# A change to a kernel

A Trainium2 kernel in raw Bass. Each change is traced through the code before it is run; then its result is given, and at the end why.

## The inputs

From the reference program:

~~~python
D_MODEL = 1024
BATCH = 1
SEQ = 512
DEPTH = 2
RG_WIDTH = 1024
RG_BLOCKS = 16
RG_BLOCK_DIM = RG_WIDTH // RG_BLOCKS
CONV_WIDTH = 4
RG_C = 8.0
SB_HEADS = 8
SB_HEAD_DIM = 64
SB_WIDTH = SB_HEADS * SB_HEAD_DIM
FOX_HEADS = 8
FOX_HEAD_DIM = 64
FOX_WIDTH = FOX_HEADS * FOX_HEAD_DIM
N_BRANCHES = 3
D_FF = 2816
Q_BLOCK = 128
N_SUBLAYERS = 3
EPS = 1e-6
IN_SIZES = (RG_WIDTH, RG_WIDTH, 3 * SB_WIDTH, 3 * FOX_WIDTH, FOX_HEADS, N_BRANCHES * D_MODEL)
N_IN = sum(IN_SIZES)
kernel_name = "hybrid_rglru_stickbreak_fox_macaron_adaln"
_drawn_inputs = setup_inputs
def setup_inputs(seed: int = 0) -> dict:
    key = jax.random.key(seed)
    ks = jax.random.split(key, 32)
    f32 = jnp.float32
    L, D = DEPTH, D_MODEL
    def nrm(k, shape, fan_in, mult=1.0):
        return jax.random.normal(k, shape, f32) * (mult * fan_in ** -0.5)
    def gain(k, shape):
        return 1.0 + 0.01 * jax.random.normal(k, shape, f32)
    def small(k, shape):
        return 0.01 * jax.random.normal(k, shape, f32)
    a_c = jax.random.uniform(ks[12], (L, RG_WIDTH), f32, 0.9, 0.999)
    a = a_c ** (1.0 / RG_C)
    rg_lam = jnp.log(a) - jnp.log1p(-a)
    return {
        "x": jax.random.normal(ks[0], (BATCH, SEQ, D), f32),
        "c": jax.random.normal(ks[1], (BATCH, D), f32),
        "ffn1_norm": gain(ks[2], (L, D)),
        "ffn1_w1": nrm(ks[3], (L, D, D_FF), D),
        "ffn1_w3": nrm(ks[4], (L, D, D_FF), D),
        "ffn1_w2": nrm(ks[5], (L, D_FF, D), D_FF),
        "mix_norm": gain(ks[6], (L, D)),
        "w_in": nrm(ks[7], (L, D, N_IN), D),
        "conv_w": nrm(ks[8], (L, CONV_WIDTH, RG_WIDTH), CONV_WIDTH),
        "conv_b": small(ks[9], (L, RG_WIDTH)),
        "rg_wa": nrm(ks[10], (L, RG_BLOCKS, RG_BLOCK_DIM, RG_BLOCK_DIM), RG_BLOCK_DIM),
        "rg_ba": small(ks[11], (L, RG_WIDTH)),
        "rg_wx": nrm(ks[13], (L, RG_BLOCKS, RG_BLOCK_DIM, RG_BLOCK_DIM), RG_BLOCK_DIM),
        "rg_bx": small(ks[14], (L, RG_WIDTH)),
        "rg_lam": rg_lam,
        "fox_bf": jax.random.uniform(ks[15], (L, FOX_HEADS), f32, 2.0, 5.0),
        "merge_b": small(ks[16], (L, N_BRANCHES * D)),
        "w_rg": nrm(ks[17], (L, RG_WIDTH, D), RG_WIDTH),
        "w_sb": nrm(ks[18], (L, SB_WIDTH, D), SB_WIDTH),
        "w_fox": nrm(ks[19], (L, FOX_WIDTH, D), FOX_WIDTH),
        "w_o": nrm(ks[20], (L, D, D), D),
        "ffn2_norm": gain(ks[21], (L, D)),
        "ffn2_w1": nrm(ks[22], (L, D, D_FF), D),
        "ffn2_w3": nrm(ks[23], (L, D, D_FF), D),
        "ffn2_w2": nrm(ks[24], (L, D_FF, D), D_FF),
        "ada_w": nrm(ks[25], (L, D, N_SUBLAYERS * 3 * D), D, 0.1),
        "ada_b": small(ks[26], (L, N_SUBLAYERS * 3 * D)),
        "final_norm": gain(ks[27], (D,)),
        "final_ada_w": nrm(ks[28], (D, 2 * D), D, 0.1),
        "final_ada_b": small(ks[29], (2 * D,)),
    }
def setup_inputs(seed=0):
    import zlib
    import numpy as np
    out = dict(_drawn_inputs(seed))
    spreads = {}
    factors = {'ffn1_norm': 8.0,
     'mix_norm': 7.141,
     'rg_ba': 40.046,
     'rg_bx': 32.16,
     'merge_b': 25.251,
     'ffn2_norm': 27.759,
     'final_norm': 39.027,
     'final_ada_b': 4.052,
     'conv_b': 5.665}
    for name, (base, spread) in spreads.items():
        noise = np.random.default_rng([zlib.crc32(name.encode()), seed]).standard_normal(out[name].shape)
        drawn = base * np.exp(spread * noise) if base else spread * noise
        out[name] = __import__('jax').numpy.asarray(drawn.astype(out[name].dtype))
    for name, factor in factors.items():
        out[name] = (out[name] * factor).astype(out[name].dtype)
    return out
~~~

## The kernel

This version passes the check below. Parts that the changes do not touch are left out, as marked.

~~~python
from contextlib import ExitStack
import concourse.bass as bass
from concourse import mybir
F32 = mybir.dt.float32
F32R = mybir.dt.float32r
ALU = mybir.AluOpType
ACT = mybir.ActivationFunctionType
AX = mybir.AxisListType
P = 128
D = 1024
T = 512
DEPTH = 2
DFF = 2816
KD = D // P
KF = DFF // P
UB = 8
# ... lines 17 to 19 left out
TT = T // P
EPS = 1e-6
HALF = (slice(0, T // 2), slice(T // 2, T))
NEG = -(2.0 ** 100)
FFN_UNITS = 2 * KF + KF * KD // UB
U_FFN = (0, FFN_UNITS + 88)
U_RG = FFN_UNITS
U_QKV = U_RG + 3 * KD
U_TAIL = U_QKV + 3 * PAIRS + KD
U_WO = U_TAIL + 3 * KD
UNITS = 2 * FFN_UNITS + 88
AHEAD = 3
RAW, RING = 2, 4
# ... lines 33 to 47 left out
V_CONVW = 96
V_CONVB, V_BA, V_BX, V_LAM = 128, 136, 144, 152
V_MERGEB = 160
# ... lines 51 to 56 left out
SB_ORDER = (1, 2, 0)
PART = [slice(512, NS), slice(0, 512)]
INSIDE = [n for n in range(KD) if (n + 1) * KF % UB]
# ... lines 60 to 71 stand in the diff
            return ctx.enter_context(nc.sbuf_tensor(name, shape, dt))
        def sig(name, per_layer=0, before=0):
            return Signal(ctx.enter_context(nc.semaphore(name)), per_layer, before)
        x = sb("x", [P, KD, T])
        h_hi = sb("h_hi", [P, KD, T], F32R)
        h_lo = sb("h_lo", [P, KD, T], F32R)
        raw = [sb(f"raw{i}", [P, UB, P]) for i in range(RAW)]
        w_hi = [sb(f"w_hi{i}", [P, UB, P], F32R) for i in range(RING)]
        w_lo = [sb(f"w_lo{i}", [P, UB, P], F32R) for i in range(RING)]
# ... lines 81 to 107 left out
        def at(name, offset, shape, dt=F32):
            size = 4
            for s in shape[1:]:
                size *= s
            assert offset + size <= ARENA, (name, offset + size)
            return nc.alloc_sbuf_tensor_at(name, shape, dt, offset=base + offset)
# ... lines 114 to 116 left out
        tmp = [at(f"tmp{i}", 98304 + 2048 * i, [P, T]) for i in range(4)]
        sqsum = at("sqsum", 102400, [P, T])
        rstd = at("rstd", 106496, [P, T])
        ada0 = [at(f"ada0_{i}", 4096 * G0 * i, [P, G0, D]) for i in range(16 // G0)]
        fin = [at(f"fin{i}", 4096 * i, [P, 2, T]) for i in range(KD // 2)]
# ... lines 122 to 127 left out
        part = at("part", 49152, [P, KD, T])
# ... lines 129 to 153 left out
        mx_hi = at("mx_hi", 65536, [P, KD, T], F32R)
        mx_lo = at("mx_lo", 81920, [P, KD, T], F32R)
        bank = [ctx.enter_context(nc.psum_tensor(f"bank{i}", [P, T], F32)) for i in range(8)]
# ... lines 157 to 162 left out
        raw_loaded = [sig(f"raw_loaded{i}", 16 * UNITS // RAW) for i in range(RAW)]
# ... lines 164 to 170 left out
        unit_hi = sig("unit_hi", UNITS)
        unit_lo = sig("unit_lo", UNITS)
        unit_done = sig("unit_done", UNITS)
        ada_done = sig("ada_done", 72, 16)
# ... lines 175 to 184 stand in the diff
        xr_ready = sig("xr_ready", 48)
        hf_ready = sig("hf_ready", 48)
        hh_ready = sig("hh_ready", 48)
        hl_ready = sig("hl_ready", 48)
# ... lines 189 to 255 left out
        mxh = sig("mxh", KD)
        mxl = sig("mxl", KD)
# ... lines 258 to 267 stand in the diff
            sp.dma_start(c_act[:, :], c_rows).then_inc(c_loaded.sem, 16)
            sp.dma_start(vec[:, :], vecs[0]).then_inc(vec_loaded.sem, 16)
            for n in range(0, KD, 2):
                sp.dma_start(x[:, n:n + 2, :], x_in[n:n + 2].rearrange("n p t -> p n t")).then_inc(x_loaded.sem, 16)
            for g in range(16 // G0):
                sp.dma_start(ada0[g][:, :, :], ada_w[G0 * g:G0 * g + G0].rearrange("n p t -> p n t"))\
# ... lines 274 to 280 stand in the diff
                        sp.dma_start(wf_raw[:, :, :], wf[l]).then_inc(wf_loaded.sem, 16)
                    if 4 <= u < 48:
# ... lines 283 to 286 left out
                    if u == U_RG + 4:
                        sp.wait_ge(unit_done.sem, unit_done.at(l, U_RG))
                        sp.dma_start(wab_raw[:, :, :, :], wab[l]).then_inc(wab_loaded.sem, 16)
                    if u == U_FFN[1] + 1:
                        sp.wait_ge(sg_ready.sem, sg_ready.at(l, 2 * KD))
                        sp.dma_start(vec[:, :], vecs[l + 1]).then_inc(vec_loaded.sem, 16)
                    if u == U_FFN[1] + 5:
# ... lines 294 to 301 stand in the diff
                    sp.dma_start(out[n:n + 2, :, HALF[h]].rearrange("n p t -> p n t"), fin[n // 2][:, :, HALF[h]])\
                        .then_inc(out_stored.sem, 16)
            sp.wait_ge(out_stored.sem, 16 * KD)
        @block.gpsimd
        def _(gp):
            def const(i, fn):
                if i:
                    gp.wait_ge(consts.sem, i)
# ... lines 310 to 321 left out
            def lo(l, u):
                gp.wait_ge(unit_hi.sem, unit_hi.at(l, u + 1))
                s = u % RING
                nc.gpsimd.tensor_tensor(w_lo[s][:, :, :], raw[u % RAW][:, :, :], w_hi[s][:, :, :].bitcast(F32),
                                        ALU.subtract).then_inc(unit_lo.sem, 1)
            def wab_lo_part(l, c):
# ... lines 328 to 362 stand in the diff
                    act.wait_ge(xr_ready.sem, xr_ready.at(l, j + 1))
# ... lines 364 to 376 stand in the diff
                    if f:
                        tick(l, u0 + 2 * f)
                    tick(l, u0 + 2 * f + 1)
                    if f:
                        g_round(l, s, f - 1)
                    act.wait_ge(unit_done.sem, unit_done.at(l, u0 + 2 * f + 2))
                    if f >= 2:
                        act.wait_ge(g_ready.sem, g_ready.at(l, s * KF + f - 1))
                    A(tmp[f % 2][:, :], bank[2 * (f % 2)][:, :], ACT.Silu).then_inc(silu_ready.sem, 1)
                tick(l, u0 + 2 * KF)
                g_round(l, s, KF - 1)
                u = 2 * KF + 1
                for n in range(KD - 1):
# ... lines 390 to 408 stand in the diff
            def rg_1(l, c):
                u = U_X(c)
                if c % 2:
                    tick(l, u)
                act.wait_ge(unit_done.sem, unit_done.at(l, u + 1))
                if c >= 2:
                    act.wait_ge(ix_ready.sem, ix_ready.at(l, c - 1))
                A(xa[c % 2][:, :], bank[2 * (c % 2)][:, :], ACT.Identity, bias=vec[:, V_CONVB + c:V_CONVB + c + 1],
                  scale=vec[:, V_CONVW + 24 + c:V_CONVW + 25 + c]).then_inc(xa0_ready.sem, 1)
# ... lines 418 to 423 left out
                act.wait_ge(unit_done.sem, unit_done.at(l, u + 2))
# ... lines 425 to 427 left out
            def rg_2(l, c0, nxt):
# ... lines 429 to 431 left out
                for c in both:
                    s, b = c % 2, 4 + 2 * (c % 2)
                    act.wait_ge(unit_done.sem, unit_done.at(l, U_GATE0(c) + 1))
                    A(part[:, c, :], bank[2 * s + 1][:, :], ACT.Sigmoid,
                      bias=vec[:, V_MERGEB + c:V_MERGEB + c + 1]).then_inc(sg0_ready.sem, 1)
# ... lines 437 to 444 left out
                for c in both:
# ... lines 446 to 450 left out
                    A(gt[c % 2][:, :], gr[c % 2][:, :], ACT.Tanh, scale=pos_sp[:, c:c + 1]).then_inc(t_ready.sem, 1)
                nc.scalar.preload_act_table_set("natural_log_exp_and_others")
                for c in both:
                    act.wait_ge(t_ready.sem, t_ready.at(l, c + 1))
                    A(gr[c % 2][:, :], gr[c % 2][:, :], ACT.Exp, scale=neg_sp[:, c:c + 1]).then_inc(a_ready.sem, 1)
# ... lines 456 to 491 left out
            def v_round(l, p):
# ... lines 493 to 497 left out
                src = bank[7][:, :].rearrange("p (j e d) -> p j e d", j=TT, e=2)
# ... lines 499 to 501 left out
            def sb_1(l, p, e):
# ... lines 503 to 512 left out
                for part in PART:
                    A(e_f[e][:, part], e_f[e][:, part], ACT.Ln, bias=one_col[:, 0:1]).then_inc(lnp_ready.sem, 1)
            def sb_2(l, p, e):
                n = 2 * p + e
                act.wait_ge(suf_done.sem, suf_done.at(l, 3 * n + 3))
                for c, (o, w) in enumerate(CHUNK):
                    A(e_f[e][:, o:o + w], bank[ZB[e][c]][:, 0:w], ACT.Exp).then_inc(w_ready.sem, 1)
            def fx_1(l, p, e):
                n = 2 * (p - 4) + e
                act.wait_ge(max_ready.sem, max_ready.at(l, TT * n + TT))
                for i in range(TT):
                    b, o = FX_AT[i]
                    A(e_f[e][:, 512 * b + o:512 * b + o + P * (i + 1)], bank[ZB[e][b]][:, o:o + P * (i + 1)], ACT.Exp,
                      bias=negmax[:, e, i:i + 1], accum_out=psums[:, e, i:i + 1]).then_inc(p_ready.sem, 1)
# ... lines 527 to 531 left out
            def y_round(l, p):
# ... lines 533 to 535 left out
                if p == 4:
                    act.wait_ge(unit_done.sem, unit_done.at(l, U_WRG(KD - 1) + 1))
                A((ys_hi if p < 4 else yf_hi)[:, p % 4, :], bank[7][:, :], ACT.Copy).then_inc(ybh.sem, 1)
            def merge(l, n):
                u = U_TAIL + 3 * n
                for g in range(2):
                    tick(l, u + g)
                    act.wait_ge(unit_done.sem, unit_done.at(l, u + g + 1))
                    if n >= 2:
                        act.wait_ge(mx_step.sem, mx_step.at(l, 4 * (n - 1)))
                    A(tmp[2 * (n % 2) + g][:, :], bank[2 * (n % 2) + g][:, :], ACT.Sigmoid,
                      bias=vec[:, V_MERGEB + 8 * g + 8 + n:V_MERGEB + 8 * g + 9 + n]).then_inc(sg_ready.sem, 1)
                tick(l, u + 2)
                act.wait_ge(mx_step.sem, mx_step.at(l, 4 * n + 4))
                A(mx_hi[:, n, :], part[:, n, :], ACT.Copy).then_inc(mxh.sem, 1)
# ... lines 551 to 553 left out
            for dst, src in ((ident_r, ident[:, :]), (ntri_r, tmp[0][:, 128:256]), (nones_r, tmp[0][:, 0:128]),
                             (ones_r, tmp[0][:, 256:384]), (mask_sb, tmp[1][:, 128:256]),
                             (mask_fx, tmp[1][:, 256:384])):
                A(dst[:, :], src, ACT.Copy).then_inc(consts_v.sem, 1)
# ... lines 558 to 560 left out
            act.wait_ge(consts_v.sem, 10)
            nc.scalar.preload_act_table_set("natural_log_exp_and_others")
# ... lines 563 to 579 stand in the diff
                A(wf_hi[:, :, :], wf_raw[:, :, :], ACT.Copy).then_inc(wfh.sem, 1)
                act.wait_ge(sp_step.sem, sp_step.at(l, 1))
                A(spc[:, 1, :], spc[:, 0, :], ACT.Exp).then_inc(sp_exp.sem, 1)
# ... lines 583 to 611 left out
                    if p + 1 < PAIRS:
                        v_copy(l, p + 1)
# ... lines 614 to 634 stand in the diff
                ffn(l, 1)
            act.wait_ge(nscale_set.sem, nscale_set.at(DEPTH, 0))
            for h in range(2):
                if h:
                    norm(DEPTH, -1, 1)
                for k in range(KD):
# ... lines 641 to 646 stand in the diff
            def ada_tile(l, a):
                col = (a + 16) % 72
# ... lines 649 to 655 left out
            def scale_col(l, k, vnorm, group):
                dve.wait_ge(mod_set.sem, mod_set.at(l, k))
                V.scalar_tensor_tensor(out=nscale[:, group, :], in0=mod[:, 24 * group + 8:24 * group + 16], scalar=1.0,
                                       in1=vec[:, vnorm:vnorm + 8], op0=ALU.add,
                                       op1=ALU.mult).then_inc(nscale_set.sem, 1)
            def gate_col(l, s, group, half):
# ... lines 662 to 689 stand in the diff
                                       op0=ALU.mult, op1=ALU.add).then_inc(x_ready.sem, 1)
            def ffn(l, s):
                u0 = U_FFN[s]
                tiles = (lambda u: [u] if u < 56 else []) if s == 0 else (
                    lambda u: [56 + u - 6] if 6 <= u < 22 else [])
                def gl(f):
                    dve.wait_ge(gh_ready.sem, gh_ready.at(l, s * KF + f + 1))
                    V.tensor_tensor(g_lo[:, f, :], tmp[2 + f % 2][:, :], g_hi[:, f, :].bitcast(F32),
# ... lines 698 to 720 left out
                for n in range(KD - 1):
                    if n in INSIDE:
                        dve.wait_ge(down_done.sem, down_done.at(l, s * TILE_ENDS + INSIDE.index(n) + 1))
                    else:
                        dve.wait_ge(unit_done.sem, unit_done.at(l, u0 + 2 * KF + (n + 1) * KF // UB))
                    x_add(bank[4 + n % 2], n)
                    square_add(l, 2 * s, n)
                    if s == 0:
                        for a in ada_tiles[2 * n:2 * n + 2]:
                            ada_tile(l, a)
                if s == 0:
# ... lines 732 to 745 stand in the diff
                for j in range(3):
                    if j:
# ... lines 748 to 851 left out
            def sb_softplus(l, p, e):
                n = 2 * p + e
                for h, part in enumerate(PART):
# ... lines 855 to 860 left out
                    done = 7 * n + (2, 5)[h]
# ... lines 862 to 896 left out
            def y_rest(l, p):
                dve.wait_ge(ybh.sem, ybh.at(l, p + 1))
                hi, lo = (ys_hi, ys_lo) if p < 4 else (yf_hi, yf_lo)
                V.tensor_tensor(lo[:, p % 4, :], bank[7][:, :], hi[:, p % 4, :].bitcast(F32),
                                ALU.subtract).then_inc(ybl.sem, 1)
            def first_part(l, n):
                if n == 0:
                    dve.wait_ge(sg0_ready.sem, sg0_ready.at(l, KD))
                dve.wait_ge(unit_done.sem, unit_done.at(l, U_WRG(n) + 1))
                V.tensor_tensor(part[:, n, :], part[:, n, :], bank[7][:, :], ALU.mult).then_inc(part_ready.sem, 1)
            def merge(l, n):
                sg = [tmp[2 * (n % 2) + g] for g in range(2)]
                dve.wait_ge(sg_ready.sem, sg_ready.at(l, 2 * n + 2))
                dve.wait_ge(unit_done.sem, unit_done.at(l, U_TAIL + 3 * n + 3))
# ... lines 911 to 915 left out
                for g in range(2):
                    dve.wait_ge(mx_step.sem, mx_step.at(l, 4 * n + (1, 3)[g]))
                    V.tensor_tensor(part[:, n, :], part[:, n, :], sg[g][:, :], ALU.add).then_inc(mx_step.sem, 1)
                dve.wait_ge(mxh.sem, mxh.at(l, n + 1))
                V.tensor_tensor(mx_lo[:, n, :], part[:, n, :], mx_hi[:, n, :].bitcast(F32),
                                ALU.subtract).then_inc(mxl.sem, 1)
# ... lines 922 to 929 left out
                                       mod[:, a:a + 1]).then_inc(ada_done.sem, 1)
            for n in range(KD - 1):
# ... lines 932 to 947 stand in the diff
                V.tensor_tensor(wf_lo[:, :, :], wf_raw[:, :, :], wf_hi[:, :, :].bitcast(F32),
                                ALU.subtract).then_inc(wfl.sem, 1)
# ... lines 950 to 973 left out
                for p in range(4, PAIRS):
# ... lines 975 to 983 left out
                    if p + 1 < PAIRS:
                        k_rest(l, p + 1)
# ... lines 986 to 1009 stand in the diff
                nc.tensor.matmul(o, wh, xh, start=start, stop=False, skip_group_check=True)
                nc.tensor.matmul(o, wh, xl, start=False, stop=False, skip_group_check=True)
                return nc.tensor.matmul(o, wl, xh, start=False, stop=stop, skip_group_check=True)
            def unit(l, u, bnk, hi, lo):
                s = u % RING
                pe.wait_ge(unit_lo.sem, unit_lo.at(l, u + 1))
                for k in range(KD):
                    i = mm3(bnk, w_hi[s][:, k, :], w_lo[s][:, k, :], hi[:, k, :], lo[:, k, :], k == 0, k == KD - 1)
                i.then_inc(unit_done.sem, 1)
            def pair(l, u, b0, b1, hi, lo, ready=None):
                pe.wait_ge(unit_lo.sem, unit_lo.at(l, u + 2))
                for k in range(KD):
                    if ready:
                        pe.wait_ge(ready.sem, ready.at(l, k + 1))
                    for j, b in ((0, b0), (1, b1)):
                        s = (u + j) % RING
                        i = mm3(bank[b][:, :], w_hi[s][:, k, :], w_lo[s][:, k, :], hi[:, k, :], lo[:, k, :], k == 0,
                                k == KD - 1)
# ... lines 1028 to 1058 stand in the diff
                                 stop=True, skip_group_check=True).then_inc(sumsq.sem, 1)
            def ffn(l, s):
                u0 = U_FFN[s]
                after_norm(l, u0, 2 * s - 1)
                for f in range(2, KF):
                    pe.wait_ge(g_ready.sem, g_ready.at(l, s * KF + f - 1))
                    pair(l, u0 + 2 * f, 2 * (f % 2), 2 * (f % 2) + 1, h_hi, h_lo)
                for b in range((KD - 1) * KF):
                    n, k = divmod(b, KF)
                    u, j = divmod(b, UB)
                    if j == 0:
                        pe.wait_ge(unit_lo.sem, unit_lo.at(l, u0 + 2 * KF + u + 1))
# ... lines 1071 to 1077 stand in the diff
                    if j == UB - 1:
# ... lines 1079 to 1091 stand in the diff
                                g_hi[:, k, HALF[h]], g_lo[:, k, HALF[h]], k == 0, k == KF - 1)
                        if h == 1 and j == UB - 1:
                            i.then_inc(unit_done.sem, 1)
                        if h == 0 and k == KF - 1:
                            i.then_inc(half_done.sem, 1)
# ... lines 1097 to 1107 left out
            def scores(l, p):
# ... lines 1109 to 1123 left out
                for i in order:
                    b, o = (SB_AT if p < 4 else FX_AT)[i]
                    w = T - P * i if p < 4 else P * (i + 1)
                    dst = [bank[ZB[e][b]][:, o:o + w] for e in range(2)]
# ... lines 1128 to 1137 left out
                for e in range(2):
                    for i in order:
                        b, o = (SB_AT if p < 4 else FX_AT)[i]
                        w = T - P * i if p < 4 else P * (i + 1)
                        dst = bank[ZB[e][b]][:, o:o + w]
                        if p < 4:
                            last = nc.tensor.matmul(dst[:, 0:P], ident_r[:, :], mask_sb[:, :], start=False, stop=False,
                                                    skip_group_check=True)
# ... lines 1146 to 1153 left out
            def suffix(l, p, e):
                for i in (3, 2, 1, 0):
# ... lines 1156 to 1160 left out
                    for j in range(i, TT):
                        bj, oj = SB_AT[j]
                        w = T - P * j
                        dst = bank[ZB[e][b]][:, o + P * (j - i):o + P * (j - i) + w]
# ... lines 1165 to 1170 left out
            def turn(l, p, e):
                pe.wait_ge(pn_ready.sem, pn_ready.at(l, TT * (2 * (p - 4) + e) + TT))
                for j in (0, 1, 3, 2):
                    b, o = SB_AT[j]
                    for i in range(j, TT):
                        bi, oi = FX_AT[i]
                        src = 512 * bi + oi + P * j
# ... lines 1178 to 1181 left out
            def values(l, p, e):
# ... lines 1183 to 1190 left out
                for j in range(TT):
                    b, o = SB_AT[j]
                    w = T - P * j
                    src = slice(512 * b + o, 512 * b + o + w)
# ... lines 1195 to 1218 left out
            def w_rg(l, n):
# ... lines 1220 to 1222 left out
                    pe.wait_ge(ybl.sem, ybl.at(l, n // 2))
                else:
                    pe.wait_ge(vl.sem, vl.at(l, n // 2 + 1))
# ... lines 1226 to 1232 stand in the diff
                for k in range(KD):
                    i = mm3(bank[7][0:HEADS, :], wf_hi[:, k, :], wf_lo[:, k, :], h_hi[:, k, :], h_lo[:, k, :], k == 0,
# ... lines 1235 to 1282 left out
                for n in range(KD):
# ... lines 1284 to 1293 left out
                    s = (u + 2) % RING
                    pe.wait_ge(unit_lo.sem, unit_lo.at(l, u + 3))
                    for j in range(KD):
                        hi, lo = (ys_hi, ys_lo) if j < 4 else (yf_hi, yf_lo)
                        i = mm3(bank[4 + 2 * (n % 2) + j // 4][:, :], w_hi[s][:, j, :], w_lo[s][:, j, :],
# ... lines 1299 to 1332 stand in the diff
            units[u:u + 2 * KF:2] = cols(w1)
            units[u + 1:u + 2 * KF:2] = cols(w3)
            d = cols(w2).transpose(0, 2, 1, 3).reshape(-1, UB, P, P)
            units[u + 2 * KF:u + FFN_UNITS] = d.transpose(0, 2, 1, 3)
        ffn(o + U_FFN[0], g["ffn1_w1"][l], g["ffn1_w3"][l], g["ffn1_w2"][l])
        ffn(o + U_FFN[1], g["ffn2_w1"][l], g["ffn2_w3"][l], g["ffn2_w2"][l])
# ... lines 1339 to 1396 left out
~~~

## The check

Each version is built for the chip and then run in the instruction-level simulator with its race detector on. The run must end, and the outputs must be finite and agree with the reference within bounds. A version can fail by a data race, a semaphore race, a deadlock, NaN or inf, wrong values, a read of memory that it has not written, or a refusal by the build. The simulator fills memory that was never written with NaN and refuses most reads of bytes that still belong to an earlier tile. The race detector takes semaphore waits and drains, with what follows from them, as order. Queue order serves between TensorE's matmuls and transposes, except in the row-tile case below; on another engine it does not order a compute instruction's write after an earlier compute instruction's read, whatever the distance. It also counts as data races, when nothing orders them, two engines on one PSUM bank and 32-partition quadrant, reads included; two matmuls from different row tiles of one tiling mode into one bank and quadrant; and two Pool instructions in which different Q7 cores both read or both write the same 16 partitions, the cores being counted from each operand's start partition. A wait on an engine's compute instruction covers its earlier compute instructions. Most reads of SBUF or PSUM bytes last written under another tensor's name are refused, padding included.

## Change 1, to the kernel above

~~~diff
--- before.py
+++ after.py
@@ -60,12 +60,21 @@
 TILE_ENDS = len(INSIDE)
 QUAD = 32
 G0 = 2
+X_BASE = {-1: -9, 0: 0, 1: 9, 2: 19}
+SQ_BASE = {-1: -8, 0: 0, 1: 8, 2: 17}
+def X_AT(m, n, h=None):
+    if h is None:
+        return X_BASE[m] + n + 1
+    if m == 1:
+        return X_BASE[m] + 2 * h + n + 1
+    return X_BASE[m] + h + n + 1
 class Signal:
     def __init__(self, sem, per_layer, before=0):
         self.sem, self.per_layer, self.before = sem, per_layer, before
     def at(self, l, k):
-        assert k + self.before > 0
-        return l * self.per_layer + (k + self.before)
+        count = l * self.per_layer + (k + self.before)
+        assert count > 0
+        return count
 def trunk(nc, w_units, ada_w, vecs, wf, wab, c_rows, x_in, out):
     with ExitStack() as ctx:
         def sb(name, shape, dt=F32):
@@ -175,10 +184,10 @@
         mod_set = sig("mod_set", 3, 1)
         nscale_set = sig("nscale_set", 3, 1)
         gate_set = sig("gate_set", 3)
-        x_ready = sig("x_ready", 27)
-        sq_ready = sig("sq_ready", 27, 9)
-        sqsum_ready = sig("sqsum_ready", 24, 8)
-        half_done = sig("half_done", 3)
+        x_ready = sig("x_ready", 28)
+        sq_ready = sig("sq_ready", 28, 9)
+        sqsum_ready = sig("sqsum_ready", 25, 8)
+        half_done = sig("half_done", 4)
         sumsq = sig("sumsq", 6, 2)
         ln_ready = sig("ln_ready", 6, 2)
         rstd_ready = sig("rstd_ready", 6, 2)
@@ -258,10 +267,11 @@
         block = ctx.enter_context(nc.Block())
         @block.sync
         def _(sp):
-            def load_unit(l, u, idx=None):
+            def load_unit(l, u):
+                if l * UNITS + u >= DEPTH * UNITS:
+                    return
                 sp.wait_ge(unit_lo.sem, unit_lo.at(l, u - RAW + 1))
-                idx = l * UNITS + u if idx is None else idx
-                sp.dma_start(raw[u % RAW][:, :, :], w_units[idx]).then_inc(raw_loaded[u % RAW].sem, 16)
+                sp.dma_start(raw[u % RAW][:, :, :], w_units[l * UNITS + u]).then_inc(raw_loaded[u % RAW].sem, 16)
             def load_ada(l, a):
                 sp.wait_ge(ada_done.sem, ada_done.at(l, a - 1))
                 sp.dma_start(ada[a % 2][:, :], ada_w[l * 72 + a + 16]).then_inc(ada_loaded[a % 2].sem, 16)
@@ -274,7 +284,7 @@
                     .then_inc(ada0_loaded[g].sem, 16)
                 if 2 <= g < 2 + RAW:
                     sp.dma_start(raw[g - 2][:, :, :], w_units[g - 2]).then_inc(raw_loaded[g - 2].sem, 16)
-            with sp.Fori(0, DEPTH) as l:
+            for l in range(DEPTH):
                 for u in range(RAW, UNITS + RAW):
                     load_unit(l, u)
                     if u == 4:
@@ -294,8 +304,6 @@
                         sp.wait_ge(unit_done.sem, unit_done.at(l, U_WO + KD))
                     if U_FFN[1] + 10 <= u < U_FFN[1] + 26:
                         load_ada(l, 56 + u - U_FFN[1] - 10)
-            for u in range(RAW, AHEAD):
-                load_unit(DEPTH, u, u)
             for h in range(2):
                 for n in range(0, KD, 2):
                     sp.wait_ge(fin_ready.sem, KD * h + n + 2)
@@ -328,35 +336,39 @@
                 gp.wait_ge(wabh.sem, wabh.at(l, c + 1))
                 nc.gpsimd.tensor_tensor(wab_lo[c % 2][:, :, :], wab_raw[:, c, :, :],
                                         wab_hi[c % 2][:, :, :].bitcast(F32), ALU.subtract).then_inc(wabl.sem, 1)
-            with gp.Fori(0, DEPTH) as l:
+            for l in range(DEPTH):
                 for u in range(UNITS):
                     lo(l, u)
                     for c in range(KD):
                         if u == U_X(c) + 3:
                             wab_lo_part(l, c)
-            for u in range(AHEAD):
-                lo(DEPTH, u)
         @block.scalar
         def _(act):
             A = nc.scalar.activation
             def tick(l, u):
                 n = u + AHEAD
+                if l * UNITS + n >= DEPTH * UNITS:
+                    return
                 slot = n % RAW
                 act.wait_ge(raw_loaded[slot].sem, raw_loaded[slot].at(l, 16 * (n // RAW + 1)))
-                if n >= RING:
+                if l or n >= RING:
                     act.wait_ge(unit_done.sem, unit_done.at(l, n - RING + 1))
                 A(w_hi[n % RING][:, :, :], raw[slot][:, :, :], ACT.Copy).then_inc(unit_hi.sem, 1)
-            def square(l, m, n, cols=slice(0, T)):
+            def square(l, m, n, h=None):
+                cols = slice(0, T) if h is None else HALF[h]
+                if m >= 0:
+                    act.wait_ge(x_ready.sem, x_ready.at(l, X_AT(m, n, h)))
                 if n >= 3:
-                    act.wait_ge(sqsum_ready.sem, sqsum_ready.at(l, 8 * m + n - 2))
-                A((tmp[n % 2] if n else sqsum)[:, cols], x[:, n, cols], ACT.Square).then_inc(sq_ready.sem, 1)
+                    act.wait_ge(sqsum_ready.sem, sqsum_ready.at(l, SQ_BASE[m] + n - 2))
+                dst = sqsum if n == 0 else bank[RS] if n == KD - 1 and h == 0 else tmp[n % 2]
+                A(dst[:, cols], x[:, n, cols], ACT.Square).then_inc(sq_ready.sem, 1)
             def norm(l, m, h):
                 act.wait_ge(sumsq.sem, sumsq.at(l, 2 * m + h + 1))
                 A(rstd[:, HALF[h]], bank[BS][:, HALF[h]], ACT.Ln, bias=eps_col[:, 0:1], scale=1.0 / D)\
                     .then_inc(ln_ready.sem, 1)
                 act.wait_ge(ln_ready.sem, ln_ready.at(l, 2 * m + h + 1))
-                A(rstd[:, HALF[h]], rstd[:, HALF[h]], ACT.Exp, scale=-0.5).then_inc(rstd_ready.sem, 1)
-            def h_round(l, m, group, h, ticks=()):
+                A(bank[RS][:, HALF[h]], rstd[:, HALF[h]], ACT.Exp, scale=-0.5).then_inc(rstd_ready.sem, 1)
+            def h_round(l, m, group, h, between={}):
                 act.wait_ge(nscale_set.sem, nscale_set.at(l, m + 1))
                 for k in range(KD):
                     j = 16 * (m + 1) + 8 * h + k
@@ -364,13 +376,12 @@
                     shift, scale = mod[:, 24 * group + k:24 * group + k + 1], nscale[:, group, k:k + 1]
                     A(h_hi[:, k, HALF[h]], tmp[k % 2][:, HALF[h]], ACT.Identity, bias=shift,
                       scale=scale).then_inc(hh_ready.sem, 1)
-                    if k >= 2:
-                        act.wait_ge(hl_ready.sem, hl_ready.at(l, j - 1))
-                    A(tmp[2 + k % 2][:, HALF[h]], tmp[k % 2][:, HALF[h]], ACT.Identity, bias=shift,
+                    if k or h:
+                        act.wait_ge(hl_ready.sem, hl_ready.at(l, j))
+                    A(bank[HF][:, HALF[h]], tmp[k % 2][:, HALF[h]], ACT.Identity, bias=shift,
                       scale=scale).then_inc(hf_ready.sem, 1)
-                    for after, u in ticks:
-                        if k == after:
-                            tick(l, u)
+                    if k in between:
+                        between[k]()
             def ffn(l, s):
                 u0 = U_FFN[s]
                 for f in range(KF):
@@ -390,19 +401,11 @@
                     while u < 2 * KF + ((n + 1) * KF + UB - 1) // UB:
                         tick(l, u0 + u)
                         u += 1
-                    act.wait_ge(x_ready.sem, x_ready.at(l, 18 * s + n + 1))
                     square(l, 2 * s, n)
                 nc.scalar.preload_act_table_set("natural_log_exp_and_others")
-                act.wait_ge(x_ready.sem, x_ready.at(l, 18 * s + 8))
-                square(l, 2 * s, KD - 1, HALF[0])
+                square(l, 2 * s, KD - 1, 0)
+                norm(l, 2 * s, 0)
                 tick(l, u0 + FFN_UNITS - 2)
-                norm(l, 2 * s, 0)
-                if s == 0:
-                    h_round(l, 0, 1, 0, ((1, u0 + FFN_UNITS - 1), (5, u0 + FFN_UNITS)))
-                else:
-                    tick(l, u0 + FFN_UNITS - 1)
-                act.wait_ge(x_ready.sem, x_ready.at(l, 18 * s + 9))
-                square(l, 2 * s, KD - 1, HALF[1])
             def g_round(l, s, f):
                 act.wait_ge(g_ready.sem, g_ready.at(l, s * KF + f + 1))
                 A(g_hi[:, f, :], tmp[2 + f % 2][:, :], ACT.Copy).then_inc(gh_ready.sem, 1)
@@ -563,17 +566,23 @@
             act.wait_ge(x_loaded.sem, 16 * KD // 2)
             for n in range(KD - 1):
                 square(0, -1, n)
-            square(0, -1, KD - 1, HALF[0])
-            square(0, -1, KD - 1, HALF[1])
+            square(0, -1, KD - 1, 0)
+            square(0, -1, KD - 1, 1)
             norm(0, -1, 0)
             for u in range(-AHEAD, 0):
                 tick(0, u)
-            with act.Fori(0, DEPTH) as l:
-                h_round(l, -1, 0, 0, ((2, 0),))
+            for l in range(DEPTH):
+                if l == 0:
+                    h_round(l, -1, 0, 0, {2: lambda: tick(l, 0)})
+                else:
+                    h_round(l, -1, 0, 0, {0: lambda: tick(l - 1, UNITS - 1), 3: lambda: square(l - 1, 2, KD - 1, 1),
+                                          4: lambda: tick(l, 0)})
                 norm(l, -1, 1)
                 h_round(l, -1, 0, 1)
                 nc.scalar.preload_act_table_set("silu_and_others")
                 ffn(l, 0)
+                h_round(l, 0, 1, 0, {0: lambda: tick(l, FFN_UNITS - 1), 3: lambda: square(l, 0, KD - 1, 1),
+                                     4: lambda: tick(l, FFN_UNITS)})
                 norm(l, 0, 1)
                 h_round(l, 0, 1, 1)
                 act.wait_ge(wf_loaded.sem, wf_loaded.at(l, 16))
@@ -614,21 +623,20 @@
                 nc.scalar.preload_act_table_set("sigmoid_and_others")
                 for n in range(KD):
                     merge(l, n)
-                for n in range(KD):
+                for n in range(KD - 1):
                     tick(l, U_WO + n)
-                    if n % 2 == 1 and n < KD - 1:
-                        for i in (n - 1, n):
-                            act.wait_ge(x_ready.sem, x_ready.at(l, 9 + i + 1))
-                            square(l, 1, i)
-                act.wait_ge(x_ready.sem, x_ready.at(l, 9 + 7))
-                square(l, 1, KD - 2)
+                    if n % 2 == 1:
+                        square(l, 1, n - 1)
+                        square(l, 1, n)
                 nc.scalar.preload_act_table_set("natural_log_exp_and_others")
-                act.wait_ge(x_ready.sem, x_ready.at(l, 9 + 8))
-                square(l, 1, KD - 1, HALF[0])
+                square(l, 1, KD - 2, 0)
+                square(l, 1, KD - 1, 0)
                 norm(l, 1, 0)
-                h_round(l, 1, 2, 0, ((2, U_FFN[1]),))
-                act.wait_ge(x_ready.sem, x_ready.at(l, 9 + 9))
-                square(l, 1, KD - 1, HALF[1])
+                tick(l, U_WO + KD - 1)
+                def second_squares():
+                    square(l, 1, KD - 2, 1)
+                    square(l, 1, KD - 1, 1)
+                h_round(l, 1, 2, 0, {2: second_squares, 4: lambda: tick(l, U_FFN[1])})
                 norm(l, 1, 1)
                 h_round(l, 1, 2, 1)
                 nc.scalar.preload_act_table_set("silu_and_others")
@@ -641,6 +649,8 @@
                     act.wait_ge(xr_ready.sem, xr_ready.at(DEPTH, 8 * h + k + 1))
                     t = fin[k // 2][:, k % 2, HALF[h]]
                     A(t, t, ACT.Identity, bias=mod[:, k:k + 1], scale=nscale[:, 0, k:k + 1]).then_inc(fin_ready.sem, 1)
+                    if h == 0 and k == 3:
+                        square(DEPTH - 1, 2, KD - 1, 1)
         @block.vector
         def _(dve):
             V = nc.vector
@@ -662,28 +672,33 @@
                 V.tensor_scalar(gatec[:, :], mod[:, 24 * group + 16:24 * group + 24], 1.0, half, ALU.add,
                                 ALU.mult).then_inc(gate_set.sem, 1)
                 dve.wait_ge(gate_set.sem, gate_set.at(l, s + 1))
-            def square_add(l, m, n, cols=slice(0, T), h=0):
+            def square_add(l, m, n, h=None):
                 if n == 0:
                     return
-                dve.wait_ge(sq_ready.sem, sq_ready.at(l, 9 * m + n + h + 1))
+                cols = slice(0, T) if h is None else HALF[h]
+                done = SQ_BASE[m] + X_AT(m, n, h) - X_BASE[m] - 1
+                dve.wait_ge(sq_ready.sem, sq_ready.at(l, X_AT(m, n, h)))
                 if n > 1:
-                    dve.wait_ge(sqsum_ready.sem, sqsum_ready.at(l, 8 * m + n + h - 1))
-                V.tensor_tensor(sqsum[:, cols], sqsum[:, cols], tmp[n % 2][:, cols],
+                    dve.wait_ge(sqsum_ready.sem, sqsum_ready.at(l, done - 1))
+                src = bank[RS] if n == KD - 1 and h == 0 else tmp[n % 2]
+                V.tensor_tensor(sqsum[:, cols], sqsum[:, cols], src[:, cols],
                                 ALU.add).then_inc(sqsum_ready.sem, 1)
-            def h_tiles(l, m, h):
+            def h_tiles(l, m, h, between={}):
                 dve.wait_ge(rstd_ready.sem, rstd_ready.at(l, 2 * m + h + 1))
                 j0 = 16 * (m + 1) + 8 * h
                 def rest(k):
                     dve.wait_ge(hf_ready.sem, hf_ready.at(l, j0 + k + 1))
-                    V.tensor_tensor(h_lo[:, k, HALF[h]], tmp[2 + k % 2][:, HALF[h]],
+                    V.tensor_tensor(h_lo[:, k, HALF[h]], bank[HF][:, HALF[h]],
                                     h_hi[:, k, HALF[h]].bitcast(F32), ALU.subtract).then_inc(hl_ready.sem, 1)
                 for k in range(KD):
                     if k >= 2:
                         dve.wait_ge(hf_ready.sem, hf_ready.at(l, j0 + k - 1))
-                    V.tensor_tensor(tmp[k % 2][:, HALF[h]], x[:, k, HALF[h]], rstd[:, HALF[h]],
+                    V.tensor_tensor(tmp[k % 2][:, HALF[h]], x[:, k, HALF[h]], bank[RS][:, HALF[h]],
                                     ALU.mult).then_inc(xr_ready.sem, 1)
                     if k:
                         rest(k - 1)
+                    if k in between:
+                        between[k]()
                 rest(KD - 1)
             def x_add(bnk, n, cols=slice(0, T)):
                 V.scalar_tensor_tensor(out=x[:, n, cols], in0=bnk[:, cols], scalar=gatec[:, n:n + 1], in1=x[:, n, cols],
@@ -732,14 +747,12 @@
                     mod_bias(l, 56, 24, 72)
                     scale_col(l, 2, V_NORM2, 1)
                     scale_col(l, 2, V_NORM3, 2)
-                dve.wait_ge(half_done.sem, half_done.at(l, 2 * s + 1))
+                dve.wait_ge(half_done.sem, half_done.at(l, 3 * s + 1))
                 x_add(bank[5], KD - 1, HALF[0])
-                square_add(l, 2 * s, KD - 1, HALF[0], 0)
-                if s == 0:
-                    h_tiles(l, 0, 0)
-                dve.wait_ge(unit_done.sem, unit_done.at(l, u0 + FFN_UNITS))
+                square_add(l, 2 * s, KD - 1, 0)
+            def last_half(l, s):
+                dve.wait_ge(unit_done.sem, unit_done.at(l, U_FFN[s] + FFN_UNITS))
                 x_add(bank[7], KD - 1, HALF[1])
-                square_add(l, 2 * s, KD - 1, HALF[1], 1)
             def rg_1(l, c):
                 s = c % 2
                 dve.wait_ge(xa0_ready.sem, xa0_ready.at(l, c + 1))
@@ -932,16 +945,20 @@
                 square_add(0, -1, n)
                 ada_tile_0(n)
             for h in range(2):
-                square_add(0, -1, KD - 1, HALF[h], h)
+                square_add(0, -1, KD - 1, h)
             ada_tile_0(KD - 1)
             for a in range(KD, 16):
                 ada_tile_0(a)
             mod_bias(0, 0, 0, 16)
             scale_col(0, 0, V_NORM1, 0)
-            with dve.Fori(0, DEPTH) as l:
-                h_tiles(l, -1, 0)
+            for l in range(DEPTH):
+                if l == 0:
+                    h_tiles(l, -1, 0)
+                else:
+                    h_tiles(l, -1, 0, {3: lambda: last_half(l - 1, 1), 5: lambda: square_add(l - 1, 2, KD - 1, 1)})
                 h_tiles(l, -1, 1)
                 ffn(l, 0)
+                h_tiles(l, 0, 0, {3: lambda: last_half(l, 0), 5: lambda: square_add(l, 0, KD - 1, 1)})
                 h_tiles(l, 0, 1)
                 gate_col(l, 1, 1, 1.0)
                 dve.wait_ge(wfh.sem, wfh.at(l, 1))
@@ -986,24 +1003,33 @@
                     y_rest(l, p)
                 for n in range(KD):
                     merge(l, n)
-                for n in range(KD - 1):
+                for n in range(KD - 2):
                     dve.wait_ge(unit_done.sem, unit_done.at(l, U_WO + n + 1))
-                    x_add(bank[WO_BANK(n)], n)
+                    x_add(bank[n % 4], n)
                     square_add(l, 1, n)
-                dve.wait_ge(half_done.sem, half_done.at(l, 2))
-                x_add(bank[WO_BANK(KD - 1)], KD - 1, HALF[0])
-                square_add(l, 1, KD - 1, HALF[0], 0)
-                h_tiles(l, 1, 0)
-                dve.wait_ge(unit_done.sem, unit_done.at(l, U_WO + KD))
-                x_add(bank[4], KD - 1, HALF[1])
-                square_add(l, 1, KD - 1, HALF[1], 1)
+                for n in (KD - 2, KD - 1):
+                    dve.wait_ge(half_done.sem, half_done.at(l, n - KD + 4))
+                    x_add(bank[WO_LAST[0][n - KD + 2]], n, HALF[0])
+                    square_add(l, 1, n, 0)
+                def second_adds():
+                    dve.wait_ge(unit_done.sem, unit_done.at(l, U_WO + KD))
+                    for n in (KD - 2, KD - 1):
+                        x_add(bank[WO_LAST[1][n - KD + 2]], n, HALF[1])
+                def second_sums():
+                    for n in (KD - 2, KD - 1):
+                        square_add(l, 1, n, 1)
+                h_tiles(l, 1, 0, {2: second_adds, 4: second_sums})
                 h_tiles(l, 1, 1)
                 ffn(l, 1)
             for h in range(2):
                 dve.wait_ge(rstd_ready.sem, rstd_ready.at(DEPTH, -2 + h + 1))
                 for k in range(KD):
-                    V.tensor_tensor(fin[k // 2][:, k % 2, HALF[h]], x[:, k, HALF[h]], rstd[:, HALF[h]],
+                    V.tensor_tensor(fin[k // 2][:, k % 2, HALF[h]], x[:, k, HALF[h]], bank[RS][:, HALF[h]],
                                     ALU.mult).then_inc(xr_ready.sem, 1)
+                    if h == 0 and k == 3:
+                        last_half(DEPTH - 1, 1)
+                    if h == 0 and k == 5:
+                        square_add(DEPTH - 1, 2, KD - 1, 1)
         @block.tensor
         def _(pe):
             def mm3(o, wh, wl, xh, xl, start, stop):
@@ -1028,31 +1054,41 @@
                         if k == KD - 1:
                             i.then_inc(unit_done.sem, 1)
             def after_norm(l, u, m):
-                for h in range(2):
-                    for f in range(2):
-                        if h == 0:
-                            pe.wait_ge(unit_lo.sem, unit_lo.at(l, u + 2 * f + 2))
-                        for k in range(KD):
-                            if h == 0 and f == 1 and k == 0:
-                                sum_squares(l, m, 1)
-                            e = 16 * (m + 1) + 8 * h + k + 1
-                            if f == 0:
-                                pe.wait_ge(hh_ready.sem, hh_ready.at(l, e))
-                            for j in (2 * f, 2 * f + 1):
-                                for w in (w_hi, w_lo):
-                                    nc.tensor.matmul(bank[j][:, HALF[h]], w[(u + j) % RING][:, k, :],
-                                                     h_hi[:, k, HALF[h]], start=h == 0 and k == 0 and w is w_hi,
-                                                     stop=False, skip_group_check=True)
-                            if f == 0:
-                                pe.wait_ge(hl_ready.sem, hl_ready.at(l, e))
-                            for j in (2 * f, 2 * f + 1):
-                                i = nc.tensor.matmul(bank[j][:, HALF[h]], w_hi[(u + j) % RING][:, k, :],
-                                                     h_lo[:, k, HALF[h]], start=False, stop=k == KD - 1,
-                                                     skip_group_check=True)
-                                if h == 1 and k == KD - 1:
-                                    i.then_inc(unit_done.sem, 1)
+                def part(h, k, js):
+                    e = 16 * (m + 1) + 8 * h + k + 1
+                    if js[0] == 0:
+                        pe.wait_ge(hh_ready.sem, hh_ready.at(l, e))
+                    if h == 0 and k == 0:
+                        pe.wait_ge(unit_lo.sem, unit_lo.at(l, u + js[-1] + 1))
+                    for j in js:
+                        for w in (w_hi, w_lo):
+                            nc.tensor.matmul(bank[j][:, HALF[h]], w[(u + j) % RING][:, k, :], h_hi[:, k, HALF[h]],
+                                             start=h == 0 and k == 0 and w is w_hi, stop=False, skip_group_check=True)
+                    if js[0] == 0:
+                        pe.wait_ge(hl_ready.sem, hl_ready.at(l, e))
+                    for j in js:
+                        i = nc.tensor.matmul(bank[j][:, HALF[h]], w_hi[(u + j) % RING][:, k, :], h_lo[:, k, HALF[h]],
+                                             start=False, stop=k == KD - 1, skip_group_check=True)
+                        if h == 1 and k == KD - 1:
+                            i.then_inc(unit_done.sem, 1)
+                for k in range(KD):
+                    if k == KD - 1:
+                        sum_squares(l, m, 1)
+                    part(0, k, (0, 1))
+                    if k >= 3:
+                        part(0, k - 3, (2,))
+                for k in range(KD - 3, KD):
+                    part(0, k, (2,))
+                for k in range(KD):
+                    part(0, k, (3,))
+                for k in range(KD):
+                    part(1, k, (0, 1))
+                    if k >= 4:
+                        part(1, k - 4, (2, 3))
+                for k in range(KD - 4, KD):
+                    part(1, k, (2, 3))
             def sum_squares(l, m, h):
-                pe.wait_ge(sqsum_ready.sem, sqsum_ready.at(l, 8 * m + 7 + h))
+                pe.wait_ge(sqsum_ready.sem, sqsum_ready.at(l, SQ_BASE[m] + 7 + (2 * h if m == 1 else h)))
                 if h:
                     pe.wait_ge(ln_ready.sem, ln_ready.at(l, 2 * m + 1))
                 nc.tensor.matmul(bank[BS][:, HALF[h]], ones_r[:, :].bitcast(F32), sqsum[:, HALF[h]], start=h == 0,
@@ -1071,7 +1107,7 @@
                     if n == 0:
                         pe.wait_ge(gl_ready.sem, gl_ready.at(l, s * KF + k + 1))
                     if k == 0 and n >= 2:
-                        pe.wait_ge(x_ready.sem, x_ready.at(l, 18 * s + n - 1))
+                        pe.wait_ge(x_ready.sem, x_ready.at(l, X_BASE[2 * s] + n - 1))
                     sl = (2 * KF + u0 + u) % RING
                     i = mm3(bank[4 + n % 2][:, :], w_hi[sl][:, j, :], w_lo[sl][:, j, :], g_hi[:, k, :], g_lo[:, k, :],
                             k == 0, k == KF - 1)
@@ -1079,13 +1115,13 @@
                         i.then_inc(unit_done.sem, 1)
                     elif k == KF - 1:
                         i.then_inc(down_done.sem, 1)
-                pe.wait_ge(x_ready.sem, x_ready.at(l, 18 * s + KD - 2))
+                pe.wait_ge(x_ready.sem, x_ready.at(l, X_BASE[2 * s] + KD - 2))
                 for h in range(2):
                     for k in range(KF):
                         u, j = divmod((KD - 1) * KF + k, UB)
                         if j == 0 and h == 0:
                             pe.wait_ge(unit_lo.sem, unit_lo.at(l, u0 + 2 * KF + u + 1))
-                        if h == 1 and k == 10:
+                        if h == 1 and k == 6:
                             sum_squares(l, 2 * s, 0)
                         sl = (2 * KF + u0 + u) % RING
                         i = mm3(bank[5 + 2 * h][:, HALF[h]], w_hi[sl][:, j, :], w_lo[sl][:, j, :],
@@ -1226,7 +1262,7 @@
                 unit(l, U_WRG(n), bank[7][:, :], ya_hi, ya_lo)
             pe.wait_ge(consts_v.sem, 10)
             sum_squares(0, -1, 0)
-            with pe.Fori(0, DEPTH) as l:
+            for l in range(DEPTH):
                 ffn(l, 0)
                 after_norm(l, U_RG, 0)
                 pe.wait_ge(wfl.sem, wfl.at(l, 1))
@@ -1299,34 +1335,35 @@
                                 hi[:, j % 4, :], lo[:, j % 4, :], j % 4 == 0, j % 4 == 3)
                     i.then_inc(unit_done.sem, 1)
                 pe.wait_ge(sg_ready.sem, sg_ready.at(l, 2 * KD))
-                pair(l, U_WO, WO_BANK(0), WO_BANK(1), mx_hi, mx_lo, mxl)
-                for n in range(2, KD - 1):
+                pair(l, U_WO, 0, 1, mx_hi, mx_lo, mxl)
+                for n in range(2, KD - 2):
                     if n >= 4:
-                        pe.wait_ge(x_ready.sem, x_ready.at(l, 9 + n - 3))
-                    unit(l, U_WO + n, bank[WO_BANK(n)][:, :], mx_hi, mx_lo)
-                pe.wait_ge(x_ready.sem, x_ready.at(l, 9 + KD - 4))
+                        pe.wait_ge(x_ready.sem, x_ready.at(l, X_AT(1, n - 4)))
+                    unit(l, U_WO + n, bank[n % 4][:, :], mx_hi, mx_lo)
+                pe.wait_ge(x_ready.sem, x_ready.at(l, X_AT(1, 3)))
                 pe.wait_ge(unit_lo.sem, unit_lo.at(l, U_WO + KD))
-                for h, b in ((0, WO_BANK(KD - 1)), (1, 4)):
-                    sl = (U_WO + KD - 1) % RING
-                    for k in range(KD):
-                        i = mm3(bank[b][:, HALF[h]], w_hi[sl][:, k, :], w_lo[sl][:, k, :], mx_hi[:, k, HALF[h]],
-                                mx_lo[:, k, HALF[h]], k == 0, k == KD - 1)
-                    i.then_inc((half_done, unit_done)[h].sem, 1)
+                for h in range(2):
+                    for n in (KD - 2, KD - 1):
+                        sl = (U_WO + n) % RING
+                        for k in range(KD):
+                            i = mm3(bank[WO_LAST[h][n - KD + 2]][:, HALF[h]], w_hi[sl][:, k, :], w_lo[sl][:, k, :],
+                                    mx_hi[:, k, HALF[h]], mx_lo[:, k, HALF[h]], k == 0, k == KD - 1)
+                        i.then_inc((half_done, unit_done)[h].sem, 1)
                 sum_squares(l, 1, 0)
                 ffn(l, 1)
             sum_squares(DEPTH, -1, 1)
 ZB = [(4, 5, 6), (1, 2, 3)]
 def QKV_BANK(p, j):
     return j if p == 0 else 0
-def WO_BANK(n):
-    return n % 4
+RS, HF = 4, 5
+WO_LAST = ((4, 5), (3, 7))
 def _layout(inputs):
     import numpy as np
     g = {k: np.asarray(v, dtype=v.dtype) for k, v in inputs.items()}
     def cols(w):
         k, n = w.shape
         return w.reshape(k // P, P, n // P, P).transpose(2, 1, 0, 3)
-    units = np.zeros((DEPTH * UNITS + RAW, P, UB, P), np.float32)
+    units = np.zeros((DEPTH * UNITS, P, UB, P), np.float32)
     for l in range(DEPTH):
         o = l * UNITS
         def ffn(u, w1, w3, w2):
~~~

### Trace

**Step 1, inventory.**
- Header: `X_BASE`, `SQ_BASE`, `X_AT`; `Signal.at` asserts the final count.
- Periods: `x_ready` 28, `sq_ready` 28, `sqsum_ready` 25, `half_done` 4.
- SP, Pool: loops unrolled in Python, units past 440 dropped.
- ACT: `tick` guards; `square` takes `h` and uses `bank[RS]` for n=7, h=0; `norm` writes `bank[RS]`; `h_round` writes `bank[HF]` and calls `between`; the end of `ffn`, the WO squares and the final round are rearranged.
- DVE: `square_add`, `h_tiles`, `last_half`, `second_adds`, `second_sums`, final loop.
- PE: `after_norm` rewritten, `sum_squares` counts, k==6, WO split over `WO_LAST`.
- Tail: `RS, HF = 4, 5`, smaller `units`.

**Step 2, x counts.** ffn1 makes 7+2=9 increments. WO makes 6 (n=0..5), then n=6,7 h0, then n=6,7 h1, which is 10 and reaches 19. ffn2 makes 9, reaching 28. `X_AT(1,6,0)`=16, `X_AT(1,7,0)`=17, `X_AT(1,6,1)`=18, `X_AT(1,7,1)`=19, and `X_AT(2,7,1)`=28. All match the DVE order. Squares per layer are also 9+10+9=28, after 9 at the start.

**Step 3, sums.** m=0 gives 8, m=1 gives 5+4=9, m=2 gives 8: 25. `done` for m=1, n=6, h=1 is 8+8=16, one after n=7 h0 at 15. `sum_squares` for m=1 waits for 15 and 17, both right. At the end `at(DEPTH, 0)` is 50+8=58, and 8+50 increments exist. `half_done` takes 1, then 2 and 3, then 4; the waits `3*s+1` and `n-KD+4` give exactly these.

**Step 4, can ticks meet a missing unit?** UNITS is 132+88=220, a multiple of RING and RAW. `tick(0,219)` prepares 222 and waits for `unit_done` 219; `tick(1,0)` prepares 223 and waits for 220, since `if l or n >= RING` now covers it. In layer 1, n≥220 returns. SP drops units 440 and 441 and Pool runs 440 `lo` calls, so nobody waits on a dropped one.

**Step 5, end of an FFN.** Bank 4 holds n=6 and bank 5 half 0 holds n=7. ACT writes `bank[RS]` only after `x_ready` for n=7 h0, which covers the bank 4 and bank 5 reads; PE is then in bank 7. `norm(...,0)` needs `sumsq`, issued at h=1, k=6. `tick` 64 needs unit 63, done at k=5. Nothing on ACT holds up that PE matmul.

Inside `h_round` for m=0, `tick(65)` needs unit 64, which PE finishes alone. DVE after k=3 waits for `unit_done` 66 and adds from bank 7. ACT after k=3 waits for that x; it had needed only `rest(2)`, issued before `last_half`. DVE k=4 needs hf for k=2 and then k=3, and both precede the ACT square. `rest(4)` at k=5 needs hf of k=4, after the square. No cycle appears.

**Step 6, do RS and HF collide between ACT and DVE?** The PSUM page says that even different addresses in one bank and quadrant collide. For HF, each ACT write waits `hl_ready.at(l, j)`, which for k=0, h=1 is `rest(7)` of half 0; each read waits `hf_ready`. The k=0, h=0 write follows the x wait of Step 5. For RS, the Exp for half 1 comes after ACT waited xr for k=7, the last read of half 0. Reads of half 1 wait `rstd_ready`. Both banks alternate strictly.

**Step 7, operand rules.** The new DVE operations take one PSUM input, float32, beside an SBUF input. ACT may write float32 to PSUM. Every half read was written under that bank name by the preceding Square, Exp or Identity.

**Step 8, does PE reuse 4 or 5 too early?** The down projection for n=0 starts bank 4 without an x wait, but waits `gl_ready`, which DVE posts after `h_tiles`. After m=0, PE must pass `hl_ready` of half 1, k=7, before leaving `after_norm`; this covers every RS and HF read. BS is defined in left-out lines. A value of 5 would collide with HF and cannot be excluded from the printed lines, though skipping 6 in `WO_LAST` suggests BS is 6.

**Step 9, WO.** n=0..5 use banks 0..3; n=4 waits `X_AT(1,0)`, n=5 `X_AT(1,1)`. n=6 h1 goes to bank 3 after `X_AT(1,3)`=13. Banks 4, 5 and 7 were read by the merge before `mxl`. The bank 3 h1 add happens after k=2 of `h_tiles`. Could `after_norm` write bank 3 meanwhile? `part(0,k,(3,))` follows `part(0,7,(0,1))`, whose `hl_ready` wait is for `rest(7)`, after `second_adds`. Squares (4,5) follow `tick(U_WO+5)`, needing unit 4, which needs only x_add 0. `unit_done` rises for n=6 then n=7 in the h=1 pass, so the slot frees correctly.

**Step 10, `after_norm`.** Bank 2 starts at k=3 and waits unit u+2, made by a tick at k=0 or earlier; bank 3 waits unit u+3, ticked at k=4. `sum_squares(l,m,1)` sits before `part(0,7)`; its DVE sums come by k=5. `start` occurs once per bank on half 0, so half 1 finds clear bits and overwrites, as the PSUM page states. Completion order is units 0,1 then 2,3.

**Step 11, shared SBUF bytes.** `sqsum` (102400) is `tmp[2]`; `h_round` no longer writes `tmp[2]`, so the late half sum survives. Late squares use half 1 of tmp[0] or tmp[1] while `h_tiles` uses half 0. The first half-1 multiply waits `rstd_ready`, which follows PE's read and hence `square_add`. `gatec` stays until after `last_half`.

**Step 12, final loop.** DVE writes fin k=0..3, half 0, before `last_half` waits for PE, while PE still reads g for half 1. g_hi and g_lo need 90112 bytes of the arena and their offsets are left out. The fin writes touch 2048k to 2048k+1023. With g rows of 2048 bytes at 2048-aligned offsets, these are half-0 bytes, whose reads ended before `half_done`; PE now reads `HALF[1]`. From k=4 the write follows `unit_done`. Alignment is unseen but natural, since 45056 is 22 rows.

**Step 13, weighing.** All counts agree, and no wait cycle was found. The riskiest accesses are RS and HF in PSUM, closed by `act.wait_ge(hl_ready.sem, hl_ready.at(l, j))` and the xr wait for k=7, and the early fin writes, closed by the half split. Unseen values of BS and the g offsets leave some doubt. The forecast is a pass.

Verdict before the run: it passes the check (chance of passing: 82 in 100).

### Result

The version passed the check. It also gave the right result on a Trainium2 chip.

## Why change 1 passed

A near version deadlocked:

~~~text
DeadlockException: Deadlock detected!
simulate(): machine quiescent with 6 timeline(s) still parked — deadlock:
  Core 0: PL is stuck at I-2278 (TensorTensor, kernel.py:334): unit_hi (Sem122) is 442 and must be >= 443. Everything found on this core that adds to it has run; ACT I-5775 (Activation, kernel.py:357) is the last in program order.
  Core 0: ACT is stuck at I-23061 (EventSemaphore, just after kernel.py:652): barrier_Pool_Activation_PE_DVE_SP_release (Sem97) is 0 and must be >= 1. PL I-23070 (EventSemaphore) would add 4, but comes 4 instructions after I-2278, where PL is stuck.
[cut]
~~~

From that version to this one:

~~~diff
--- before.py
+++ after.py
@@ -268,8 +268,9 @@
         @block.sync
         def _(sp):
-            def load_unit(l, u, idx=None):
+            def load_unit(l, u):
+                if l * UNITS + u >= DEPTH * UNITS:
+                    return
                 sp.wait_ge(unit_lo.sem, unit_lo.at(l, u - RAW + 1))
-                idx = l * UNITS + u if idx is None else idx
-                sp.dma_start(raw[u % RAW][:, :, :], w_units[idx]).then_inc(raw_loaded[u % RAW].sem, 16)
+                sp.dma_start(raw[u % RAW][:, :, :], w_units[l * UNITS + u]).then_inc(raw_loaded[u % RAW].sem, 16)
             def load_ada(l, a):
                 sp.wait_ge(ada_done.sem, ada_done.at(l, a - 1))
@@ -304,6 +305,4 @@
                     if U_FFN[1] + 10 <= u < U_FFN[1] + 26:
                         load_ada(l, 56 + u - U_FFN[1] - 10)
-            for u in range(RAW, AHEAD):
-                load_unit(DEPTH, u, u)
             for h in range(2):
                 for n in range(0, KD, 2):
@@ -344,6 +343,4 @@
                         if u == U_X(c) + 3:
                             wab_lo_part(l, c)
-            for u in range(AHEAD):
-                lo(DEPTH, u)
         @block.scalar
         def _(act):
@@ -351,4 +348,6 @@
             def tick(l, u):
                 n = u + AHEAD
+                if l * UNITS + n >= DEPTH * UNITS:
+                    return
                 slot = n % RAW
                 act.wait_ge(raw_loaded[slot].sem, raw_loaded[slot].at(l, 16 * (n // RAW + 1)))
@@ -1365,5 +1364,5 @@
         k, n = w.shape
         return w.reshape(k // P, P, n // P, P).transpose(2, 1, 0, 3)
-    units = np.zeros((DEPTH * UNITS + RAW, P, UB, P), np.float32)
+    units = np.zeros((DEPTH * UNITS, P, UB, P), np.float32)
     for l in range(DEPTH):
         o = l * UNITS
~~~

The end of the unit stream was the easiest place to break. This change moves a layer's last tick into the next layer's `h_round`, as `tick(l - 1, UNITS - 1)`. No layer follows layer 1, so `tick(1, 219)` is never issued.

The near version made 3 opening ticks, 220 for layer 0 and 219 for layer 1, which is 442. Its Pool stream still ended with `for u in range(AHEAD):` and `lo(DEPTH, u)`, whose waits are 441, 442 and 443. The message says exactly this: `unit_hi` is 442, must be >= 443, and everything that adds to it has run. ACT had reached the end barrier, which Pool could not release.

In this version `if l * UNITS + n >= DEPTH * UNITS:` in `tick` ends ACT's stream at unit 439. In layer 1 the last effective tick is 216, so the sum is 3 + 220 + 217 = 440. Pool makes 440 `lo` calls and its last wait is 440. `load_unit` has the same bound, and the separate tails are gone from SP and Pool.

The deciding rule comes from the code and the message: every awaited count needs an increment that is actually issued.

The trace in hindsight. The forecast was right. Step 4 decided it: it limits SP, ACT and Pool to 440 units. It does not total ACT's increments or notice that `tick(1, 219)` is missing, so it closes the danger without naming it. One detail is false. Step 10: "bank 3 waits unit u+3, ticked at k=4"; in layer 0's first round the call is `{2: lambda: tick(l, 0)}`, so k=2. Steps 8, 9 and 12 rested on left-out lines: the value of BS, the merge's bank reads and the offsets of g. The simulator pass settles those doubts for the checker, and the chip run gave the right result.

To carry over. When a software pipeline's last step is moved into the next layer's code, count the producer's increments after the final layer against the consumer's last wait. Check that loader, producer and consumer stop at the same unit.
